# A change to a kernel

A Trainium2 kernel in raw Bass. Each change is traced through the code before it is run; then its result is given, and at the end why.

## The inputs

From the reference program:

~~~python
D_MODEL = 2048
BATCH = 1
SEQ = 256
DEPTH = 2
D_MIX = D_MODEL
HEAD_DIM = 128
N_HEADS_A = 8
N_HEADS_B = 8
D_A = N_HEADS_A * HEAD_DIM
D_B = N_HEADS_B * HEAD_DIM
IDX_HEADS = 16
IDX_DIM = 64
TOPK_MAX = 256
Q_BLOCK = 128
RET_CHUNK = 128
N_BUCKETS = 32
MAX_EXACT = 16
MAX_DISTANCE = 128
ROPE_BASE = 10000.0
EPS = 1e-6
IN_SIZES = (D_A, HEAD_DIM, HEAD_DIM, D_A, IDX_HEADS * IDX_DIM, IDX_DIM, IDX_HEADS, D_B, D_B, D_B, D_B)
N_IN = 2 * D_A + 2 * HEAD_DIM + IDX_HEADS * IDX_DIM + IDX_DIM + IDX_HEADS + 4 * D_B
DEPTH_2 = 1
PLE_DIM = 256
D_CONV = D_MODEL // 2
CONV_K = 3
D_REC = D_MODEL // 2
HG_HEAD_DIM = 128
HG_HEADS = D_REC // HG_HEAD_DIM
HG_VDIM = D_REC // HG_HEADS
CHUNK = 64
LB_FLOOR = 1e-30
IN_SPLITS = [D_CONV, D_CONV, D_CONV, D_CONV,
             D_REC, D_REC, D_REC, D_REC,
             D_MODEL, D_MODEL]
IN_COLS = sum(IN_SPLITS)
_drawn_inputs = setup_inputs
def setup_inputs(seed=0):
    out = dict(first_inputs(seed))
    for name, value in second_inputs(seed + 1).items():
        if name != "x":
            out[name + "_2"] = value
    return out
def setup_inputs(seed=0):
    import zlib
    import numpy as np
    out = dict(_drawn_inputs(seed))
    spreads = {}
    factors = {'q_norm_gain': 8.0,
     'k_norm_gain': 8.0,
     'ret_norm_gain': 4.968,
     'norm_mix_g_2': 4.236,
     'hg_norm_g_2': 64.0,
     'ple_norm_g_2': 64.0,
     'final_norm_g_2': 7.743,
     'p_2': 8.0,
     'w_ple_gate_2': 8.0,
     'w_ple_proj_2': 8.0}
    for name, (base, spread) in spreads.items():
        noise = np.random.default_rng([zlib.crc32(name.encode()), seed]).standard_normal(out[name].shape)
        drawn = base * np.exp(spread * noise) if base else spread * noise
        out[name] = __import__('jax').numpy.asarray(drawn.astype(out[name].dtype))
    for name, factor in factors.items():
        out[name] = (out[name] * factor).astype(out[name].dtype)
    return out
~~~

## The kernel

This version passes the check below. Parts that the changes do not touch are left out, as marked.

~~~python
from contextlib import ExitStack, contextmanager
import math
import numpy as np
import concourse.bass as bass
from concourse import mybir
F32 = mybir.dt.float32
F32R = mybir.dt.float32r
BF16 = mybir.dt.bfloat16
I32 = mybir.dt.int32
U8 = mybir.dt.uint8
ALU = mybir.AluOpType
ACT = mybir.ActivationFunctionType
AX = mybir.AxisListType.X
ds = bass.ds
P = 128
D = 2048
S = 256
# ... lines 18 to 20 left out
HD = 128
NH = 8
# ... lines 23 to 62 left out
LEVELS = 7
# ... lines 64 to 68 left out
def constants():
# ... lines 70 to 74 left out
    half = HD // 2
    k[:, C_INV:C_INV + half] = np.float32(10000.0) ** (-np.arange(half, dtype=np.float32) / np.float32(half))
    lg = np.log1p(-np.exp2(-5.0 - np.arange(NH)))
    for m in range(M):
        t = (m * P + r)[:, None]
        k[:, C_QG + m * NH:C_QG + (m + 1) * NH] = np.exp(lg[None, :] * t)
        k[:, C_KG + m * NH:C_KG + (m + 1) * NH] = np.exp(-lg[None, :] * t) * SCALE
# ... lines 82 to 86 left out
    for n in range(LEVELS):
# ... lines 88 to 92 left out
class Seen:
    def __init__(self, eng, sem, start=0):
        self.eng, self.sem, self.n, self.i, self.per, self.base = eng, sem, start, None, 0, 0
    def next(self, more=1):
        self.n += more
        return self.n + self.base if self.i is None else self.i * self.per + (self.base + self.n)
    def skip(self, n):
        self.n += n
    def ahead(self, n):
        v = self.next(n)
        self.n -= n
        return v
@contextmanager
def loop(eng, turns, per):
    with eng.Fori(0, turns) as i:
        for s, n in per.items():
            s.i, s.per, s.base, s.n = i, n, s.n, 0
        yield i
        for s, n in per.items():
            assert s.n == n, (s.sem, s.n, n)
            s.i, s.n, s.base = None, s.base + turns * n, 0
def bc(ap, n):
    return ap.unsqueeze(len(ap.shape)).broadcast_to([*ap.shape, n])
def build(nc, x, c, positions, rel_bias, norm_gain, w_mod, b_mod, w_in, q_norm_gain, k_norm_gain, ret_norm_gain,
# ... lines 117 to 119 left out
    with ctx:
# ... lines 121 to 127 left out
        proj = sb("proj", [P, M, 8192])
# ... lines 129 to 131 left out
        scr = sb("scr", [P, 6144])
# ... lines 133 to 137 left out
        lbc = sb("lbc", [P, 3 * NH])
        cs = proj[:, 1, N_IN + 384:N_IN + 640].rearrange("p (a m d) -> p a m d", a=2, m=M)
        xn = sb("xn", [P, 2, M, P])
# ... lines 141 to 151 left out
        macc = scr[:, 3072:5120].rearrange("p (b e n) -> p b e n", b=2, e=2)
# ... lines 153 to 155 left out
        rb_diag = proj[:, 0, 5600:5600 + KPG * NH]
# ... lines 157 to 175 left out
        bias = scr[:, 0:3072].rearrange("p (h k) -> p h k", h=NH)
        lb_s = scr[:, 3072:3840].rearrange("p (b k) -> p b k", b=2)
        lg = scr[:, 3840:4608].rearrange("p (b k) -> p b k", b=2)
        pt = scr[:, 4608:5376].rearrange("p (b k) -> p b k", b=2)
        qt = scr[:, 5376:5888].rearrange("p (b k) -> p b k", b=2)
        ttmp = scr[:, 5888:6144]
        ttmp2 = scr[:, 5632:6144].rearrange("p (b t) -> p b t", b=2)
        idx = proj[:, 0, N_IN + 304:N_IN + 688]
        kit = scr[:, 5888:6144]
        sq = scr[:, 5376:6016]
        rqt = scr[:, 4096:5120].rearrange("p (b w t) -> p b w t", b=2, w=2)
# ... lines 187 to 196 stand in the diff
        hax = scr[:, 5632:5760]
        hy = scr[:, 5888:6144].rearrange("p (m d) -> p m d", m=M)
# ... lines 199 to 206 stand in the diff
                       sv[:, :, 0, h - 1:h].broadcast_to([P, S // (2 * h), h]))
        def of_layer(l):
            return lambda k: (one(acol, l * KT + k), one(modc, l * 48 + k), l == 0)
        def of_outputs(l):
            return lambda k: (None if k < NH else v2("ret_norm_gain", l * NH + k - NH), None)
        acc = ctx.enter_context(nc.psum_tensor("acc", [P, 2, M, CH], F32))
        tps = ctx.enter_context(nc.psum_tensor("tps", [P, 2, CH], F32))
        sps = ctx.enter_context(nc.psum_tensor("sps", [P, 2, CH], F32))
# ... lines 215 to 305 left out
        hg_in = sem("hg_in")
        hg_turned = sem("hg_turned")
        hg_sig = sem("hg_sig")
        hg_f = sem("hg_f")
        hg_ln = sem("hg_ln")
        hg_w = sem("hg_w")
        hg_b = sem("hg_b")
        hg_d1 = sem("hg_d1")
        hg_d2 = sem("hg_d2")
        hg_x1 = sem("hg_x1")
        hg_x2 = sem("hg_x2")
# ... lines 317 to 319 left out
        hg_axr = sem("hg_axr")
        hg_o = sem("hg_o")
        hg_ss = sem("hg_ss")
        hg_y = sem("hg_y")
# ... lines 324 to 355 left out
        def _(sp):
# ... lines 357 to 360 left out
            for name, ap in (("c", c), ("norm_mix_g_2", norm_mix_g_2), ("hg_norm_g_2", hg_norm_g_2),
# ... lines 362 to 365 left out
                sp.dma_start(xn[o:o + k, 0, 0, :], ap.rearrange("l (k p) -> (l k) p", p=P)).then_inc(s_vec, 16)
            o, k = V2["conv_w_2"]
            sp.dma_start(xn[o:o + k, 0, 0, :], conv_w_2[0].rearrange("t (k p) -> (t k) p", p=P)).then_inc(s_vec, 16)
            sp.dma_start(scr[:, 5376:6016], levels.rearrange("p n t -> p (n t)")).then_inc(s_levels, 16)
            def pieces(src, col, n, width=CH, kts=4):
                for j in range(RAW):
                    sp.wait_ge(raw_read, free.next(2))
                    sp.dma_start(raw[:, j, 0:kts, 0:width], src(j, col, width)).then_inc(raw_landed[j], 16)
# ... lines 374 to 408 left out
        def _(pe):
# ... lines 410 to 418 left out
            def gemm(turns, halves, group, width=CH, side=None, side_per=None, mods=((), ()), late=None, drain=True,
# ... lines 420 to 497 left out
            pe.transpose(tps[:, 0, P:P + NV2], xn[0:NV2, 0, 0, :], ident[0:NV2, 0:NV2]).then_inc(vec_turned, 1)
# ... lines 499 to 571 left out
            def index_start(t, x, first):
                if x == 12:
                    pe.wait_ge(acc_taken, taken.ahead(1))
                    pe.wait_ge(k_ready, kr.next())
                    for m in range(M):
                        tr = pe.transpose(tps[:, 0, m * P:(m + 1) * P], xn[:, 0, m, :], ident)
# ... lines 578 to 589 left out
            def gate_and_keys(l, x):
# ... lines 591 to 593 left out
                if x == 10:
                    pe.wait_ge(gate_rows, gt.next())
                    pe.wait_ge(k_ready, kr.next())
                    for m in range(M):
                        tr = pe.transpose(tps[:, 0, S + m * P:S + (m + 1) * P], xn[:, 1, m, :], ident)
                    tr.then_inc(k_turned, 1)
            def heads(t, x, first):
# ... lines 601 to 605 left out
                for b in range(2):
                    if x % 8 == 0:
                        pe.wait_ge(qn_ready, qn.next())
                        for m in range(M):
                            tr = pe.transpose(tps[:, b, m * P:(m + 1) * P], xn[:, b, m, :], ident)
# ... lines 611 to 622 left out
                    if x % 8 == 7:
                        pe.wait_ge(pt_ready, ptr.next())
                        v = [proj[:, m, VA:VA + HD] for m in range(M)]
# ... lines 626 to 629 left out
            def retention(l, u):
# ... lines 631 to 633 left out
                for b in range(2):
                    h = 2 * p + b
                    if n == 0:
                        pe.wait_ge(rot_done, rd.next())
                        for w, col in enumerate((QB, KB)):
                            for m in range(M):
                                tr = pe.transpose(tps[:, b, w * S + m * P:w * S + (m + 1) * P],
                                                  proj[:, m, col + h * HD:col + (h + 1) * HD], ident)
# ... lines 642 to 650 left out
                    if n == 4:
                        pe.wait_ge(rst_ready, rs.next())
                        pe.wait_ge(acc_taken, 2 + (NCH + 1 + 4) * l + (12 if p < 2 else 13))
                        v = [proj[:, m, VB + h * HD:VB + (h + 1) * HD] for m in range(M)]
# ... lines 655 to 658 left out
            for l in range(DEPTH):
                pe.wait_ge(mod_taken, m_taken.ahead(1))
                gemm(1, chunk_halves(2), 8, mods=pair_mods(l, 0), **({"turned_x": True} if l == 0 else {"turning": 0}))
                gemm(1, chunk_halves(2), 8, mods=pair_mods(l, 2), side=index_start, drain=False)
                gemm(1, chunk_halves(2), 8, mods=pair_mods(l, 4), side=index, drain=False)
                gemm(1, chunk_halves(2), 8, mods=pair_mods(l, 6), side=lambda t, x, first: gate_and_keys(l, x), drain=False)
                gemm(2, chunk_halves(2), 8, mods=pair_mods(l, 8), late=macc_h, side=heads,
                     side_per={a: 4 for a in (qn, qtr, prb, ptr, yr)}, drain=False)
                gemm(1, chunk_halves(2), 8, side=lambda t, x, first: retention(l, x), drain=False)
# ... lines 668 to 674 stand in the diff
                    c0 = m * P
                    def score(lv, s0, t0, h, o):
                        return pe.matmul(o, wk[:, lv, c0 + s0:c0 + s0 + h], wk[:, lv, c0 + t0:c0 + t0 + h],
                                         start=True, stop=True)
                    region = [sps[:, r // 2, (r % 2 * 2 + m) * P:(r % 2 * 2 + m + 1) * P] for r in range(4)]
                    for r in range(4):
                        score(3 + r, 0, 0, P, region[r])
                    for lv in range(3):
                        h = 64 >> lv
                        for s0 in range(0, P, 2 * h):
                            score(lv, s0, s0 + h, h, region[0][s0:s0 + h, s0 + h:s0 + 2 * h])
                    pe.matmul(tps[:, 1, c0:c0 + P], hk[:, c0:c0 + P], hq[:, c0:c0 + P], start=True, stop=True)
                pe.matmul(tps[:, 0, 0:P], wk[:, LEVELS, 0:P], wk[:, LEVELS, P:S], start=True,
# ... lines 688 to 718 stand in the diff
                with loop(pe, 4, {cin: 2, cy: 2}):
                    for b in range(2):
                        pe.wait_ge(cv_in, cin.next())
                        pe.wait_ge(cv_y, cy.next())
                        for m in range(M):
                            pe.transpose(tps[:, b, m * P:(m + 1) * P], xn[:, b, m, :], ident)
                            tr = pe.transpose(tps[:, b, S + m * P:S + (m + 1) * P], lgc[:, b, m, :], ident)
                        tr.then_inc(cv_turned, 1)
            lgc = scr[:, 3584:4096].rearrange("p (b m d) -> p b m d", b=2, m=M)
# ... lines 728 to 734 stand in the diff
            conv()
            pe.wait_ge(cv_y, cy.ahead(2))
            pe.wait_ge(cv_lo, 2 + 8)
            gemm(4, chunk_halves(1), 4, turning=NH)
            gemm(2, chunk_halves(2), 8, turning=0)
            gemm(2, chunk_halves(2), 8, turning=0)
# ... lines 741 to 744 left out
        def _(act):
# ... lines 746 to 752 left out
            for kk in range(KPG):
                act.dma_start(rb_diag[NB * kk:NB * (kk + 1), NH * kk:NH * (kk + 1)], rel_bias).then_inc(s_rb, 16)
# ... lines 755 to 759 left out
            def link(ins):
                ins.then_inc(act_link, 1)
                act.wait_ge(act_link, linked.next())
            linked = Seen(act, act_link)
            def split(turns, nh, group, width=CH, halves=2, evac=None, side=None, side_per=None, mods=((), ()),
# ... lines 765 to 769 left out
                def body(t, first):
                    own_mods = mods[0] if first else mods[1]
                    for x in range(nh):
# ... lines 773 to 780 left out
                        act.activation(w_hi[:, x % SPL, :, 0:width],
                                       raw[:, j, 2 * (x % halves):2 * (x % halves) + 2, 0:width],
                                       ACT.Copy).then_inc(hi_ready, 1)
# ... lines 784 to 797 left out
                if turns > 1:
                    per = {slot_free: nh, results: nh if evac else 0, **(side_per or {})}
                    per.update({s: 16 * nh // (RAW * halves) + 16 * len(mods[1]) for s in landed})
                    with loop(act, turns - 1, per) as i:
# ... lines 802 to 806 left out
            def turn_tile(k, scale, bias, in_place=False):
                if in_place:
                    act.activation(ht_hi[:, k, :], xt(k), ACT.Identity, scale=scale, bias=bias).then_inc(turn_hi, 1)
                    return
                act.wait_ge(turned, t_out.next())
                kw = {n: v for n, v in (("scale", scale), ("bias", bias)) if v is not None}
                act.activation(ht_hi[:, k, :], tps[:, k % 2, 0:S], ACT.Copy if bias is None else ACT.Identity,
# ... lines 814 to 820 left out
            def row_root():
                act.wait_ge(row_summed, rsum.next())
                act.activation(st[:, 2:4], st[:, 0:2], ACT.Sqrt, bias=eps, scale=1.0 / D).then_inc(root_ready, 1)
            act.wait_ge(vec_turned, 1)
            link(act.activation(vcol[:, :], tps[:, 0, 0:P + NV2], ACT.Copy))
            act.activation(v2("c", 0, KT), v2("c", 0, KT), ACT.Silu).then_inc(vec_ready, 1)
            act.wait_ge(lb_stats, 1)
            act.activation(lb_t[:, 1, :], lb_t[:, 0, :], ACT.Exp).then_inc(lb_exp, 1)
# ... lines 829 to 832 left out
            def turned_rows(k):
                act.wait_ge(xt_turned, k // 2 + 1)
                act.activation(xt(k, 2), tps[:, 0, :], ACT.Copy).then_inc(xt_ready, 1)
            def scaled_rows():
                act.wait_ge(rstd_ready, 1)
                for m in range(M):
                    for e in range(2):
                        act.activation(xs[:, m, e * 1024:(e + 1) * 1024], xres[:, m, e * 1024:(e + 1) * 1024], ACT.Copy,
                                       scale=st[:, 22 + m:23 + m]).then_inc(xs_ready, 1)
            for n in range(24):
# ... lines 843 to 855 left out
                act.activation(o, o, ACT.Relu, bias=ones, scale=-1.0).then_inc(onehot_ready, 1)
                if n == 16 or n == 17:
                    act.wait_ge(onehot_used, 16)
                    act.activation(bias[:, :, (n - 16) * P:(n - 15) * P],
                                   bias_cols[n - 16].rearrange("p (k h) -> p h k", h=NH), ACT.Copy).then_inc(bias_ready, 1)
            act.wait_ge(onehot_used, 24)
            act.activation(bias[:, :, 2 * P:3 * P], bias_cols[0].rearrange("p (k h) -> p h k", h=NH),
                           ACT.Copy).then_inc(bias_ready, 1)
# ... lines 864 to 868 left out
            def to_proj(width=CH, func=ACT.Copy, base=0, step=CH):
                def evac(g, b):
                    act.activation(proj[:, :, ds(base + g * step, width)], acc[:, b, :, 0:width], func)\
                       .then_inc(acc_taken, 1)
                return evac
            for l in range(DEPTH):
# ... lines 875 to 880 left out
                def index_keys(t, x, first):
# ... lines 882 to 885 left out
                    if x == 15:
                        act.wait_ge(k_turned, ktn.next())
                        act.activation(kit, tps[:, 0, 0:S], ACT.Copy).then_inc(kt_ready, 1)
# ... lines 889 to 892 left out
                def index_queries():
                    act.wait_ge(qi_turned, qtn.next())
                    act.activation(qt, tps[:, 0, :].rearrange("p (b t) -> p b t", b=2), ACT.Copy).then_inc(qit_ready, 1)
# ... lines 896 to 900 left out
                def norms(t, x, first):
                    if x == 0 or x == 2:
                        index_relu()
                    if x == 4 or x == 13:
                        a, z = (4, 9) if x == 4 else (0, 4)
                        act.wait_ge(sums_ready, rr.next())
                        act.activation(st[:, 24:42].rearrange("p (m h) -> p m h", m=M)[:, :, a:z],
                                       st[:, 4:22].rearrange("p (m h) -> p m h", m=M)[:, :, a:z],
                                       ACT.Sqrt, bias=eps, scale=1.0 / HD).then_inc(root_ready, 1)
                    if x == 8:
                        act.wait_ge(gate_turned, gtu.next())
                        act.activation(ttmp[0:KT, P:2 * P], tps[0:KT, 0, 0:P], ACT.Copy).then_inc(gate_rows, 1)
# ... lines 913 to 917 left out
                    if x == 14:
                        act.wait_ge(k_turned, ktn.next())
                        act.activation(ktile, tps[:, 0, S:2 * S], ACT.Copy, scale=v2("k_norm_gain", l)).then_inc(kt_ready, 1)
                def probs_columns():
                    for b in range(2):
                        act.wait_ge(probs_turned, pbt.next())
                        act.activation(pt[:, b, :], tps[:, b, 0:384], ACT.Copy).then_inc(pt_ready, 1)
                def heads(t, x, first):
# ... lines 926 to 928 left out
                    if n == 4:
                        for b in range(2):
                            act.wait_ge(qn_turned, qnt.next())
                            act.activation(qt[:, b, :], tps[:, b, 0:S], ACT.Copy, scale=v2("q_norm_gain", l))\
                               .then_inc(qt_ready, 1)
                    if n == 7:
                        for b in range(2):
                            act.wait_ge(max_ready, mx.next())
                            act.activation(lg[:, b, 0:P], lg[:, b, 0:P], ACT.Exp, bias=st[:, 44 + 2 * b:45 + 2 * b],
                                           accum_out=st[:, 48 + 2 * b:49 + 2 * b])
                            act.activation(lg[:, b, P:384], lg[:, b, P:384], ACT.Exp, bias=st[:, 45 + 2 * b:46 + 2 * b],
                                           accum_out=st[:, 49 + 2 * b:50 + 2 * b]).then_inc(probs_ready, 1)
                def retention(u):
                    if u % 6 == 4 and u < 24:
                        for b in range(2):
                            act.wait_ge(rqk_turned, rqt_t.next())
                            act.activation(rqt[:, b, :, :], tps[:, b, :].rearrange("p (w t) -> p w t", w=2), ACT.Copy)\
                               .then_inc(rqt_ready, 1)
                    if u % 6 == 2 and u >= 8:
                        for b in range(2):
                            act.wait_ge(ret_out, rout.next())
                            for m in range(M):
                                q = C_QG + m * NH + 2 * (u // 6 - 1) + b
                                r = act.activation(ro[:, b, m, :], sps[:, b, m * P:(m + 1) * P], ACT.Copy,
                                                   scale=kst[:, q:q + 1])
# ... lines 954 to 965 left out
                split(2, 16, 8, evac=up8, mods=pair_mods(l, 8), side=heads, side_per={qnt: 4, mx: 4, pbt: 4}, prior=(ends, 1), flush=False)
# ... lines 967 to 986 left out
            hgt, hgf, hgd1, hgd2, hga, hgo = (Seen(act, s) for s in (hg_turned, hg_f, hg_d1, hg_d2, hg_a, hg_o))
            hgt.skip(1)
            def hgrn_cross():
                act.wait_ge(hg_a, hga.next())
                act.activation(hax, tps[:, 0, 0:P], ACT.Copy).then_inc(hg_axr, 1)
            def hgrn_squares():
                act.wait_ge(hg_o, hgo.next())
# ... lines 994 to 1023 stand in the diff
                if col == CONV:
                    def evac(g, b):
                        act.activation(cg2[:, :, ds(g * CH, CH)], acc[:, b, :, :], ACT.Copy).then_inc(acc_taken, 1)
                elif col >= GATES:
                    evac = to_proj(func=ACT.Sigmoid, base=4096)
                elif col >= REC:
                    evac = to_proj(func=ACT.Copy if col == REC + 1024 else ACT.Silu, base=col - REC)
                else:
                    evac = to_proj(func=ACT.Silu if col == W2_END else ACT.Copy, base=col - 1024)
                if col == GATES:
                    split(n // 2, 16, 8, evac=evac, side=hgrn, side_per={s: 2 for s in (hgt, hgf, hgd1, hgd2, hga, hgo)},
# ... lines 1035 to 1043 left out
            with loop(act, 4, {cvt: 2, cvc: 2}) as i:
                for b in range(2):
                    act.wait_ge(cv_turned, cvt.next())
                    act.activation(ut[:, b, 2:258], tps[:, b, 0:S], ACT.Copy).then_inc(cv_u, 1)
                for b in range(2):
                    act.wait_ge(cv_y, cvc.next())
                    act.activation(ht_hi[:, ds(2 * i + b, 1), :].rearrange("p a t -> p (a t)"), ct[:, b, :],
                                   ACT.Copy).then_inc(cv_hi, 1)
            split(4, 8, 4, turning=NH, scales=lambda k: (v2("hg_norm_g_2", k - NH), None))
# ... lines 1053 to 1062 left out
            split(2, 16, 8, evac=to_proj(func=ACT.Sigmoid), turning=0, scales=lambda k: (v2("ple_norm_g_2", k), None))
# ... lines 1064 to 1071 left out
        def _(dve):
# ... lines 1073 to 1079 left out
            dve.sem_inc(hg_y, 1)
            dve.sem_inc(cv_y, 2)
            dve.sem_inc(cv_lo, 2)
            linked = Seen(dve, dve_link)
            def link(ins):
                ins.then_inc(dve_link, 1)
                dve.wait_ge(dve_link, linked.next())
# ... lines 1087 to 1089 left out
            def split(turns, nh, group, width=CH, halves=2, evac=None, side=None, side_per=None, mods=((), ()),
# ... lines 1091 to 1098 left out
                def body(t, first):
                    own_mods, m0 = (mods[0], m_base) if first else (mods[1], m_base + len(mods[0]))
                    for x in range(nh):
# ... lines 1102 to 1106 left out
                        dve.tensor_tensor(w_lo[:, x % SPL, :, 0:width],
                                          raw[:, j, 2 * (x % halves):2 * (x % halves) + 2, 0:width],
                                          w_hi[:, x % SPL, :, 0:width].bitcast(F32), ALU.subtract).then_inc(raw_read, 1)
# ... lines 1110 to 1125 left out
                if turns > 1:
                    per = {hi: nh, results: nh if evac else 0, **(side_per or {})}
# ... lines 1128 to 1133 left out
                    with loop(dve, turns - 1, per) as i:
# ... lines 1135 to 1142 left out
            def turn_tile(k, scale, bias, in_place=False):
                dve.wait_ge(turn_hi, t_hi.next())
                b, h, o = k % 2, ht_hi[:, k, :].bitcast(F32), ht_lo[:, k, :]
                if bias is not None:
                    dve.wait_ge(turn_lo, t_lo.next())
                    src = xt(k) if in_place else tps[:, b, 0:S]
# ... lines 1149 to 1176 left out
            dve.tensor_tensor(lb_t[:, 0, :], lp, lp, ALU.subtract).then_inc(lb_stats, 1)
# ... lines 1178 to 1255 left out
            for l in range(DEPTH):
# ... lines 1257 to 1318 left out
                def outputs(col):
                    for b in range(2):
# ... lines 1321 to 1323 left out
                        for m in range(M):
                            g = proj[:, m, ds(col + b * HD, HD)]
# ... lines 1326 to 1328 left out
                def heads(t, x, first):
                    if x % 8 == 3 and not (first and x < 8):
                        outputs(t * (-4 * HD) + (GA + (4 if x > 8 else 10) * HD))
# ... lines 1332 to 1341 left out
                def retention(u):
                    if u % 6 == 0 and u >= 6:
                        for b in range(2):
# ... lines 1345 to 1348 left out
                            dve.scalar_tensor_tensor(rst[:, b, S:S + P], sps[:, b, S:S + P], kst[:, k + NH:k + NH + 1],
# ... lines 1350 to 1360 left out
                    if u % 6 == 4 and u >= 10:
                        dve.wait_ge(ret_root, rrt.next())
                        link(dve.reciprocal(st[:, 4:8], st[:, 0:4]))
                        for n in range(4):
                            col = VB + (2 * (u // 6 - 1) + n // 2) * HD
                            r = dve.tensor_scalar(proj[:, n % 2, col:col + HD], ro[:, n // 2, n % 2, :], mv[:, n, 0:1],
                                                  st[:, 4 + n:5 + n], ALU.subtract, ALU.mult)
# ... lines 1368 to 1378 left out
                split(2, 16, 8, mods=pair_mods(l, 8), late=macc_h, side=heads,
                      side_per={sc: 4, lbr: 4, prb: 4, ho: 4, linked: 8})
                def last_outputs(t, x, first):
# ... lines 1382 to 1384 left out
                    if x == 1:
                        outputs(GA + 2 * HD)
# ... lines 1387 to 1393 left out
                def gated(g, b):
                    dve.wait_ge(gate_bc, 16 * (l + 1))
                    dve.wait_ge(x_ready, xfree.next())
                    dve.tensor_tensor(proj[:, 1, b * 1024:(b + 1) * 1024].rearrange("p (m n) -> p m n", m=M),
                                      acc[:, b, :, :],
                                      proj[:, 0, ds(g * CH, CH)].unsqueeze(1).broadcast_to([P, M, CH]),
# ... lines 1400 to 1412 left out
            hsg, hln, hwr, har, hrt = (Seen(dve, s) for s in (hg_sig, hg_ln, hg_w, hg_a, hg_rstd))
            bsc = hb.rearrange("p (m t) -> p m t", m=M)
            lfs = hs[:, 0:S].rearrange("p (m t) -> p m t", m=M)
            def hgrn_merge():
                dve.wait_ge(hg_a, har.next())
                for r in range(5):
                    dve.sem_inc(dve_passed, 1)
                    src = (sps[:, r // 2, r % 2 * S:(r % 2 + 1) * S] if r < 4 else tps[:, 1, 0:S])\
                        .rearrange("p (m t) -> p m t", m=M)
                    o = dve.copy_predicated(hat, lvm[:, r, :].unsqueeze(1).broadcast_to([P, M, P]), src)
                    if r < 4:
                        link(o)
                o.then_inc(hg_at, 1)
            def hgrn_y(g):
                dve.wait_ge(hg_rstd, hrt.next())
                for m in range(M):
                    og = proj[:, m, ds(3072 + g * HD, HD)]
# ... lines 1430 to 1444 stand in the diff
                if n == 6:
                    dve.wait_ge(hg_ln, hln.next())
                    link(dve.tensor_tensor(hs[:, 0:S], hs[:, 0:S], hs[:, S:2 * S], ALU.add))
                    for m in range(M):
# ... lines 1449 to 1469 stand in the diff
                if col == GATES:
                    link(dve.memset(hat, 0.0))
                    split(n // 2, 16, 8, side=hgrn,
                          side_per={hsg: 2, hln: 2, hwr: 2, har: 2, hrt: 2, hbd: 2, linked: 12})
                else:
                    split(n // 2, 16, 8, side=hgrn_end if col == CONV else None, turning=0 if col == REC else None,
# ... lines 1476 to 1479 left out
            with loop(dve, 4, {cuu: 2, chh: 2, cll: 2, linked: 6}) as i:
                for b in range(2):
# ... lines 1482 to 1484 left out
                    link(dve.tensor_scalar(ct[:, b, :], ut[:, b, 2:258], cw[:, ds(16 + k, 1)], None, ALU.mult))
                    link(dve.scalar_tensor_tensor(ct[:, b, :], ut[:, b, 1:257], cw[:, ds(8 + k, 1)], ct[:, b, :],
                                                  ALU.mult, ALU.add))
                    link(dve.scalar_tensor_tensor(ct[:, b, :], ut[:, b, 0:256], cw[:, ds(k, 1)], ct[:, b, :],
                                                  ALU.mult, ALU.add))
                    dve.tensor_tensor(ct[:, b, :], ct[:, b, :], tps[:, b, S:2 * S], ALU.mult).then_inc(cv_y, 1)
                for b in range(2):
                    dve.wait_ge(cv_hi, chh.next())
                    at = ds(2 * i + b, 1)
                    dve.tensor_tensor(ht_lo[:, at, :].rearrange("p a t -> p (a t)"), ct[:, b, :],
                                      ht_hi[:, at, :].rearrange("p a t -> p (a t)").bitcast(F32),
                                      ALU.subtract).then_inc(cv_lo, 1)
            def merge(g, b):
                gt = proj[:, :, ds(4096 + b * 2048 + (g - b) * (CH // 2), CH)]
                dve.tensor_tensor(gt, acc[:, b, :, :], gt, ALU.mult).then_inc(acc_taken, 1)
            split(4, 8, 4, evac=merge, turning=NH, scales=lambda k: (v2("hg_norm_g_2", k - NH), None))
            def add_x(g, b):
                xs = xres[:, :, ds(g * CH, CH)]
# ... lines 1503 to 1525 left out
        def _(pool):
# ... lines 1527 to 1529 left out
            linked = Seen(pool, pool_link)
            def link(ins):
                ins.then_inc(pool_link, 1)
                pool.wait_ge(pool_link, linked.next())
# ... lines 1534 to 1540 left out
            def turn(n, make):
                with loop(pool, n, {xfree: 2}) as i:
                    for b in range(2):
                        pool.wait_ge(turned, xfree.next())
                        make(xn[:, b, :, :], 2 * i + b).then_inc(turn_in, 1)
            def x_tile(o, k):
                return pool.tensor_tensor(o, xres[:, :, ds(k * P, P)], bc(st[:, 22:24], P), ALU.mult)
            def proj_tile(col):
                return lambda o, k: pool.tensor_copy(o, proj[:, :, ds(col + k * P, P)])
# ... lines 1550 to 1555 left out
            for l in range(DEPTH):
# ... lines 1557 to 1561 left out
                for e in range(2):
                    r = pool.tensor_copy(xn[:, 0, :, 64 * e:64 * e + 64], proj[:, :, KI:KI + ID])
# ... lines 1564 to 1569 left out
                pool.tensor_tensor(xn[:, 1, :, :], proj[:, :, KA:KA + HD], bc(rs9[:, :, 8], HD), ALU.mult)\
# ... lines 1571 to 1580 left out
                with loop(pool, 2, {qnf: 4, lbf: 4}) as i:
                    for n in range(4):
                        h, b = i * -4 + (4 + n), n % 2
                        pool.wait_ge(qn_turned, qnf.next())
                        pool.tensor_tensor(xn[:, b, :, :], proj[:, :, ds(i * (-4 * HD) + (QA + (4 + n) * HD), HD)],
                                           rs9[:, :, ds(h, 1)].broadcast_to([P, M, HD]), ALU.mult).then_inc(qn_ready, 1)
                        pool.wait_ge(logits_ready, lbf.next())
                        pool.tensor_tensor(lb_s[:, b, :], bias[:, ds(h, 1), :].rearrange("p a k -> p (a k)"), mb,
# ... lines 1589 to 1593 left out
                cos, sin = (cs[:, a, :, :].unsqueeze(1).broadcast_to([P, 2, M, HD // 2]) for a in range(2))
                half = HD // 2
                with loop(pool, 4, {linked: 2, rdone: 2}) as i:
                    for b in range(2):
                        h = 2 * i + b
                        x1, x2 = qk[:, :, :, ds(h * HD, half)], qk[:, :, :, ds(h * HD + half, half)]
# ... lines 1600 to 1604 left out
                        pool.tensor_tensor(x1, t4[0], t4[1], ALU.subtract)
# ... lines 1606 to 1608 left out
                turn(NH // 2, proj_tile(GA))
# ... lines 1610 to 1612 left out
                turn(NH // 2, lambda o, k: pool.tensor_tensor(o, proj[:, :, ds(VB + k * P, P)], proj[:, :, ds(GB + k * P, P)],
# ... lines 1614 to 1620 left out
            pool.wait_ge(rstd_ready, rstd.next())
            turn(KT // 2, x_tile)
            hin, hbr, hwr, hss = (Seen(pool, s) for s in (hg_turned, hg_b, hg_w, hg_ss))
            pool.wait_ge(acc_taken, accs.next(4))
            accs.skip(12)
            def hgrn_scale():
# ... lines 1627 to 1650 stand in the diff
            lgc = scr[:, 3584:4096].rearrange("p (b m d) -> p b m d", b=2, m=M)
            with loop(pool, 4, {cvf: 2}) as i:
                for b in range(2):
                    k = 2 * i + b
                    pool.wait_ge(cv_turned, cvf.next())
                    pool.tensor_tensor(xn[:, b, :, :], cg2[:, :, ds(k * P, P)], proj[:, :, ds(1024 + k * P, P)], ALU.mult)
                    pool.tensor_tensor(lgc[:, b, :, :], proj[:, :, ds(k * P, P)], proj[:, :, ds(2048 + k * P, P)],
                                       ALU.mult).then_inc(cv_in, 1)
            pool.wait_ge(cv_turned, cvf.ahead(2))
            turn(NH // 2, proj_tile(3072))
            pool.wait_ge(acc_taken, accs.next(8))
            turn(KT // 2, lambda o, k: pool.tensor_tensor(o, proj[:, :, ds(4096 + k * P, P)], proj[:, :, ds(6144 + k * P, P)],
# ... lines 1663 to 1683 left out
~~~

## The check

Each version is built for the chip and then run in the instruction-level simulator with its race detector on. The run must end, and the outputs must be finite and agree with the reference within bounds. A version can fail by a data race, a semaphore race, a deadlock, NaN or inf, wrong values, a read of memory that it has not written, or a refusal by the build. The simulator fills memory that was never written with NaN and refuses most reads of bytes that still belong to an earlier tile.

## Change 1, to the kernel above

~~~diff
--- before.py
+++ after.py
@@ -187,10 +187,9 @@
         rst = scr[:, 5120:5888].rearrange("p (b k) -> p b k", b=2)
         ro = proj[:, 0, 0:512].rearrange("p (b m d) -> p b m d", b=2, m=M)
         rtmp = proj[:, 1, 0:1024].rearrange("p (a w d) -> p a w d", a=4, w=4)
-        wk = scr[:, 0:2048].rearrange("p (n t) -> p n t", t=S)
-        wq = scr[:, 2048:4096].rearrange("p (n t) -> p n t", t=S)
-        hq = scr[:, 4096:4352]
-        hk = scr[:, 4352:4608]
+        wks = [scr[:, b * 2048:(b + 1) * 2048].rearrange("p (n t) -> p n t", t=S) for b in range(2)]
+        hqs = [scr[:, 4096:4352], proj[:, 0, 0:S]]
+        hks = [scr[:, 4352:4608], proj[:, 1, 0:S]]
         hs = scr[:, 4608:5120]
         hb = scr[:, 5120:5376]
         hat = scr[:, 5376:5632].rearrange("p (m t) -> p m t", m=M)
@@ -199,8 +198,8 @@
         cg2 = scr[:, 0:2048].rearrange("p (m n) -> p m n", m=M)
         ut = scr[:, 2048:2048 + 2 * 258].rearrange("p (b t) -> p b t", b=2)
         ct = scr[:, 2560 + 8:2560 + 8 + 512].rearrange("p (b t) -> p b t", b=2)
-        def level_views(dst, src):
-            for n in range(LEVELS):
+        def level_views(dst, src, levels_of=range(LEVELS)):
+            for n in levels_of:
                 h = 64 >> n
                 dv, sv = (a.rearrange("p (n two t) -> p n two t", two=2, t=h) for a in (dst[:, n, :], src))
                 yield (n, (dv[:, :, 0, :], sv[:, :, 0, :]), (dv[:, :, 1, :], sv[:, :, 1, :]),
@@ -668,7 +667,9 @@
                 gemm(1, chunk_halves(1), 8, width=TAIL, side=lambda t, x, first: retention(l, 16 + x), drain=False)
                 gemm(2, chunk_halves(2), 8, mods=pair_mods(l, 15), turning=0)
             hin, hx1, hx2, hat_r, haxr, hyr = (Seen(pe, s) for s in (hg_in, hg_x1, hg_x2, hg_at, hg_axr, hg_y))
-            def hgrn_scores():
+            hsig = Seen(pe, hg_sig, 1)
+            def hgrn_scores(w):
+                wk, hk, hq = wks[w], hks[w], hqs[w]
                 pe.wait_ge(hg_x1, hx1.next())
                 pe.wait_ge(hg_x2, hx2.next())
                 for m in range(M):
@@ -688,31 +689,30 @@
                           stop=True).then_inc(hg_a, 1)
             def hgrn_out(g):
                 pe.wait_ge(hg_at, hat_r.next())
+                pe.wait_ge(hg_axr, haxr.next())
                 pe.wait_ge(hg_y, hyr.next())
                 v = [proj[:, m, ds(2048 + g * HD, HD)] for m in range(M)]
                 pe.matmul(tps[:, 1, S:S + P], hat[:, 0, :], v[0], start=True, stop=True)
                 pe.matmul(tps[:, 1, S + P:2 * S], hat[:, 1, :], v[1], start=True, stop=False)
                 pe.matmul(tps[:, 1, S + P:2 * S], hax, v[0], start=False, stop=True).then_inc(hg_o, 1)
             def hgrn(t, x, first):
-                g, n = 2 * t + x // 8, x % 8
+                g, n, c = 2 * t + x // 8, x % 8, x // 8
                 begin = first and x < 8
-                if n == 0 and not begin:
-                    hgrn_scores()
                 if n == 1:
-                    if not begin:
-                        pe.wait_ge(hg_axr, haxr.next())
                     pe.wait_ge(hg_in, hin.next())
                     for b in range(2):
                         for m in range(M):
                             tr = pe.transpose(tps[:, 0, b * S + m * P:b * S + (m + 1) * P], xn[:, b, m, :], ident)
                     tr.then_inc(hg_turned, 1)
-                if n == 4 and not begin:
+                if n == 3 and not begin:
+                    pe.wait_ge(hg_sig, hsig.next())
+                    hgrn_scores(1 - c)
+                if n == 7 and not begin:
                     hgrn_out(g - 1)
             def hgrn_end(t, x, first):
-                if x == 0:
-                    hgrn_scores()
-                if x == 4:
-                    pe.wait_ge(hg_axr, haxr.next())
+                if x == 3:
+                    hgrn_scores(1)
+                if x == 7:
                     hgrn_out(NH - 1)
             cin, cy = Seen(pe, cv_in), Seen(pe, cv_y)
             def conv():
@@ -728,7 +728,7 @@
             for col, n in W2_PARTS:
                 if col == GATES:
                     gemm(n // 2, chunk_halves(2), 8, side=hgrn, drain=False,
-                         side_per={s: 2 for s in (hin, hx1, hx2, hat_r, haxr, hyr)})
+                         side_per={s: 2 for s in (hin, hsig, hx1, hx2, hat_r, haxr, hyr)})
                 else:
                     gemm(n // 2, chunk_halves(2), 8, side=hgrn_end if col == CONV else None, drain=col == W2_END,
                          turning=0 if col == REC else None)
@@ -994,30 +994,34 @@
                 for m in range(M):
                     act.activation(hy[:, m, :], tps[:, 1, S + m * P:S + (m + 1) * P], ACT.Square,
                                    scale=HD ** -0.5, accum_out=st[:, m:m + 1]).then_inc(hg_ss, 1)
+            def hgrn_exp(w):
+                act.wait_ge(hg_d1, hgd1.next())
+                act.wait_ge(hg_d2, hgd2.next())
+                act.activation(wks[w], wks[w], ACT.Exp).then_inc(hg_w, 1)
             def hgrn(t, x, first):
-                n = x % 8
+                n, c = x % 8, x // 8
                 begin = first and x < 8
-                if n == 4 and not begin:
-                    hgrn_cross()
+                if n == 0 and not begin:
+                    hgrn_exp(1 - c)
+                if n == 3 and not first:
+                    hgrn_squares()
                 if n == 5:
                     act.wait_ge(hg_turned, hgt.next())
                     act.activation(hs[:, 0:S], tps[:, 0, S:2 * S], ACT.Sigmoid)
-                    act.activation(hk, tps[:, 0, S:2 * S], ACT.Sigmoid, scale=-1.0)
-                    act.activation(hq, tps[:, 0, 0:S], ACT.Copy).then_inc(hg_sig, 1)
+                    act.activation(hks[c], tps[:, 0, S:2 * S], ACT.Sigmoid, scale=-1.0)
+                    act.activation(hqs[c], tps[:, 0, 0:S], ACT.Copy).then_inc(hg_sig, 1)
                 if n == 6:
                     act.wait_ge(hg_f, hgf.next())
                     act.activation(hs, hs, ACT.Ln).then_inc(hg_ln, 1)
-                if n == 7:
-                    act.wait_ge(hg_d1, hgd1.next())
-                    act.wait_ge(hg_d2, hgd2.next())
-                    act.activation(wk, wk, ACT.Exp).then_inc(hg_w, 1)
-                    if not begin:
-                        hgrn_squares()
+                if n == 7 and not begin:
+                    hgrn_cross()
             def hgrn_end(t, x, first):
-                if x == 4:
+                if x == 0:
+                    hgrn_exp(1)
+                if x == 3 or x == 11:
+                    hgrn_squares()
+                if x == 7:
                     hgrn_cross()
-                if x == 7:
-                    hgrn_squares()
             ngroups = 2 + DEPTH * (NCH + 1 + 4)
             prior = None
             for col, n in W2_PARTS:
@@ -1430,15 +1434,28 @@
                     r = dve.scalar_tensor_tensor(og, tps[:, 1, S + m * P:S + (m + 1) * P], st[:, 4 + m:5 + m], og,
                                                  ALU.mult, ALU.mult)
                 r.then_inc(hg_y, 1)
+            def hgrn_products(w, part):
+                wk, hq = wks[w], hqs[w]
+                if part == 0:
+                    dve.wait_ge(hg_w, hwr.next())
+                for _, first_half, second, mid in level_views(wk, hq, range(4) if part == 0 else range(4, LEVELS)):
+                    dve.tensor_tensor(second[0], second[0], second[1], ALU.mult)
+                if part:
+                    dve.tensor_tensor(wk[:, LEVELS, P:S], wk[:, LEVELS, P:S], hq[:, P:S], ALU.mult).then_inc(hg_x2, 1)
             def hgrn(t, x, first):
-                g, n = 2 * t + x // 8, x % 8
+                g, n, c = 2 * t + x // 8, x % 8, x // 8
                 begin = first and x < 8
-                if n == 4 and not begin:
+                wk = wks[c]
+                if n == 0 and not first:
                     hgrn_merge()
+                if (n == 1 or n == 2) and not begin:
+                    hgrn_products(1 - c, n - 1)
+                if n == 4 and not first:
+                    hgrn_y(g - 2)
                 if n == 5:
                     dve.wait_ge(hg_sig, hsg.next())
                     one_lb, floor = lbc[:, ds(g, 1)], lbc[:, ds(NH + g, 1)]
-                    dve.tensor_scalar(hk, hk, one_lb, None, ALU.mult)
+                    dve.tensor_scalar(hks[c], hks[c], one_lb, None, ALU.mult)
                     link(dve.tensor_scalar(hb, hs[:, 0:S], one_lb, floor, ALU.mult, ALU.add))
                     dve.tensor_scalar(hs[:, 0:S], hb, 2.0 ** -60, None, ALU.max)
                     dve.tensor_scalar(hs[:, S:2 * S], hb, 2.0 ** -60, 2.0 ** 60, ALU.min, ALU.mult).then_inc(hg_f, 1)
@@ -1449,21 +1466,19 @@
                         r = dve.tensor_tensor_scan(bsc[:, m, :], ones128, lfs[:, m, :], 0.0, ALU.mult, ALU.add)
                     r.then_inc(hg_b, 1)
                     dve.wait_ge(hg_b, hbd.next())
-                    for _, first_half, second, mid in level_views(wk, hb):
+                    for _, first_half, second, mid in level_views(wk, hb, range(4)):
+                        dve.tensor_tensor(second[0], second[1], mid, ALU.subtract)
+                if n == 7:
+                    for _, first_half, second, mid in level_views(wk, hb, range(4, LEVELS)):
                         dve.tensor_tensor(second[0], second[1], mid, ALU.subtract)
                     dve.tensor_copy(wk[:, LEVELS, P:S], hb[:, P:S]).then_inc(hg_d2, 1)
-                if n == 7:
-                    dve.wait_ge(hg_w, hwr.next())
-                    for _, first_half, second, mid in level_views(wk, hq):
-                        dve.tensor_tensor(second[0], second[0], second[1], ALU.mult)
-                    dve.tensor_tensor(wk[:, LEVELS, P:S], wk[:, LEVELS, P:S], hq[:, P:S], ALU.mult).then_inc(hg_x2, 1)
-                if n == 7 and not begin:
-                    hgrn_y(g - 1)
             def hgrn_end(t, x, first):
-                if x == 4:
+                if x == 0 or x == 8:
                     hgrn_merge()
-                if x == 7:
-                    hgrn_y(NH - 1)
+                if x == 1 or x == 2:
+                    hgrn_products(1, x - 1)
+                if x == 4 or x == 12:
+                    hgrn_y(NH - 2 + x // 8)
             hbd = Seen(dve, hg_b)
             for col, n in W2_PARTS:
                 accs.skip(n)
@@ -1627,24 +1642,26 @@
                 pool.wait_ge(hg_ss, hss.next(2))
                 link(pool.tensor_tensor(st[:, 2:4], st[:, 0:2], eps.broadcast_to([P, M]), ALU.add))
                 pool.tensor_tensor(st[:, 4:6], st[:, 2:4], kst[:, C_PW:C_PW + 2], ALU.pow).then_inc(hg_rstd, 1)
-            def hgrn(g, first):
+            def hgrn_inputs(g):
                 pool.wait_ge(hg_turned, hin.next())
-                pool.tensor_copy(xn[:, 0, :, :], proj[:, :, ds(g * HD, HD)])
-                pool.tensor_copy(xn[:, 1, :, :], proj[:, :, ds(1024 + g * HD, HD)]).then_inc(hg_in, 1)
+                pool.tensor_copy(xn[:, 0, :, :], proj[:, :, g * HD:(g + 1) * HD])
+                pool.tensor_copy(xn[:, 1, :, :], proj[:, :, 1024 + g * HD:1024 + (g + 1) * HD]).then_inc(hg_in, 1)
+            hgrn_inputs(0)
+            for g in range(NH):
+                wk, hk = wks[g % 2], hks[g % 2]
                 pool.wait_ge(hg_b, hbr.next())
                 for _, first_half, second, mid in level_views(wk, hb):
                     pool.tensor_tensor(first_half[0], mid, first_half[1], ALU.subtract)
                 pool.tensor_tensor(wk[:, LEVELS, 0:P], hb[:, P - 1:P].broadcast_to([P, P]), hb[:, 0:P],
                                    ALU.subtract).then_inc(hg_d1, 1)
+                if g + 1 < NH:
+                    hgrn_inputs(g + 1)
                 pool.wait_ge(hg_w, hwr.next())
                 for _, first_half, second, mid in level_views(wk, hk):
                     pool.tensor_tensor(first_half[0], first_half[0], first_half[1], ALU.mult)
                 pool.tensor_tensor(wk[:, LEVELS, 0:P], wk[:, LEVELS, 0:P], hk[:, 0:P], ALU.mult).then_inc(hg_x1, 1)
-                if not first:
+                if g:
                     hgrn_scale()
-            hgrn(0, True)
-            with loop(pool, NH - 1, {hin: 1, hbr: 1, hwr: 1, hss: 2, linked: 1}) as i:
-                hgrn(i + 1, False)
             hgrn_scale()
             pool.wait_ge(acc_taken, accs.next(8))
             cvf = Seen(pool, cv_turned)
~~~

### Trace

1. Hunks in order.
- Views: `wks[0]`=scr 0:2048 and `wks[1]`=scr 2048:4096. `hqs[1]`/`hks[1]`=proj rows 0/1, columns 0:256.
- `level_views` gains a level range.
- PE: scores move from n=0 to n=3 behind a new `hg_sig` wait. `hgrn_out` moves from n=4 to n=7 and takes the `hg_axr` wait. `side_per` gains `hsig`.
- ACT: Exp moves to n=0 of the next group, squares to n=3 of the group after that, and cross to n=7.
- DVE: merge to n=0, products to n=1 and n=2, y to n=4, and differences split over n=6 and n=7.
- Pool: the loop is unrolled, and inputs for g+1 are issued before the `hg_w` wait.

2. Counts. GATES has 4 turns of two groups, the first outside the loop.
- PE first turn: `hin` 2, and one each of `hsig`, `hx1`, `hx2`, `hat_r`, `haxr`, `hyr`. Each later turn has 2 of all. `hgrn_end` supplies the eighth score and out.
- DVE first turn: one `hwr`, no merge, no y. Later turns have 2 each; the end has one product and two merges and ys.
- DVE links per later turn: merges 2x4, n=5 2x1, n=6 2x1, total 12, equal to `linked: 12`. ACT squares: 6 in the loop and 2 at the end, 8 in all. The loop assertions hold.

3. `Seen(pe, hg_sig, 1)` first waits for 2, at g=1, n=3, before scores of group 0. That is group 1's sigmoid, after ACT has emptied tps bank 0, which scores overwrite at `tps[:, 0, 0:P]`. Does PE x=11 waiting for ACT x=13 hang? The earlier code had PE at n=1 wait for ACT's cross at n=4, three steps ahead, so two steps ahead fit the same slots.

4. PE `hgrn_out(g-1)` at n=7 waits for `hg_at` of g-1. DVE supplies it at n=0 of g+1, one step ahead and, for x=15, in the next turn. The merge needs only `hg_a`, already issued at n=3. Whether DVE and ACT can enter the next turn first depends on left-out evacuation lines; the printed lines show no cycle.

5. Reuse of `wks`. Group g+2 writes after merge g at DVE n=0 of g+2, which waited for `hg_a`. Pool writes after `hg_b`, which follows. `hks[c]` is rewritten at ACT n=5 of g+2 after `hg_turned`; that transpose follows scores g on PE, where matmuls complete in order. Both are ordered.

6. `hqs[1]` and `hks[1]` cover the inputs of groups 0 and 1. ACT writes them first at g=1, n=5, after `hg_turned`, which follows `hg_in` for group 1, so Pool has copied both. Group 2 reads from column 256. Later parts evacuate over columns 0:256 only after the CONV part, whose cross waits for scores 7. These bytes are safe.

7. `wks[0]` against `cg2`: group 6 scores finish before ACT's cross 6, ahead of CONV evacuation. `wks[1]` against `ut`, `ct`, `lgc`: these come after the last scores in the printed code. Initialisation of `ut` columns 0:2 is left out.

8. `hb`, `hs`: ACT n=0 waits for `hg_d1` and `hg_d2` of the previous group, and its later `hg_sig` gates the DVE write of `hb`. `hat`: merge g-1 follows y(g-2), which implies `hg_o`. `hax`: cross g follows squares g-1. `st[0:2]`: squares g-1 needs out g-1, which waited for `hg_y` of g-2. All close.

9. PSUM by bank. `hgrn_scores` ends each m with `pe.matmul(tps[:, 1, c0:c0 + P], hk..., hq...)`, writing bank 1 of tps, columns 0:256. `hgrn_y` reads `tps[:, 1, S + m * P:...]`, columns 256:512 of that 2 KiB bank on the same partitions. Are they ordered? At g=2, PE n=3 runs scores 1, waiting for `hg_x1`>=2, `hg_x2`>=2 and `hg_sig`>=3. DVE incremented `hg_x2` at n=2 and runs y(0) at n=4, later on its queue. Pool increments `hg_x1` for group 1 before scale 0, so that does not imply y(0). `hg_sig` 3 comes from ACT n=5; ACT's squares 0 at n=3 precede it, but no printed ACT wait there depends on DVE y(0).

10. Could the weight pipeline order it? A low-part wait for PE step 3 covers DVE sides only through step 2, or step 3 at most. y sits at step 4. The `hg_y` wait comes later, at PE n=7, for the byte overlap. Nothing printed orders y(0) with scores 1.

11. Earlier, y was at DVE n=7 and scores at PE n=0 of the next group. A low-part wait at that step, in left-out lines, could order DVE's preceding side. So the passing version does not settle how same-bank pairs are judged, and the move may remove the cover.

12. The end is weaker. `hgrn_end` on PE at x=3 calls `hgrn_scores(1)` with no `hsig` wait. Its `hg_x1` and `hg_x2` values are 8. ACT runs squares 6 at x=3, after its high part for step 3, reading tps bank 1. DVE runs y(6) at x=4. Neither is implied by `hg_x1` or `hg_x2` of group 7, so PE's write to bank 1 is unordered with both reads.

13. The Trainium skill's PSUM page states that TensorE writing and VectorE or ScalarE reading one bank and quadrant at once collide even at disjoint columns, and that guarding must be by bank. Byte disjointness does not close this.

14. Weighing. Counts, SBUF reuse and operands close. The cross-turn wait in step 4 is possible trouble in unseen lines, but no cycle is shown. The bank 1 overlap of scores with y, and with squares 6 at the end, is unordered in the printed lines. In time, y would probably finish before the late bank 1 matmul, so only a checker that works from ordering would catch it. The forecast is a PSUM bank race, with a real chance of a pass if same-bank disjoint bytes are judged by timing or bytes.

Verdict before the run: it fails with a data race (chance of passing: 48 in 100).

### Result

The version failed with a data race.

~~~text
PsumBankConflict: PSUM bank conflict (core 0): PE WRITE(tps) and the earlier DVE READ(tps) both use PSUM bank 5, partitions 0-31, and nothing orders them: the earlier instruction is DVE instruction #1402 and engine PE is only synchronized with DVE instructions through #1399.
Prior Instruction I-14988 : DVE TensorScalarPtr out=[dt.float32@proj_set:R[DVE_tmp_14986][[16384, 128], [1, 128]]] in=[dt.float32@tps_set+896:[[1024, 128], [1, 128]], dt.float32@st_set+5:[[64, 128], [1, 1]], dt.float32@proj_set:R[DVE_tmp_14986][[16384, 128], [1, 128]]] op0=AluOpType.mult reverse0=False op1=AluOpType.mult reverse1=False apply_transpose=False is_tensor_scalar_addr=False is_scalar_tensor_tensor=True is_tensor_tensor_scan=False negate_second_output=False  update:S[hg_y]++1
Current Instruction I-7424 :  PE Matmult out=[dt.float32@tps_set+512:[[1024, 128], [1, 128]]] in=[dt.float32@proj_set:[[16384, 128], [1, 128]], dt.float32@proj_set+8192:[[16384, 128], [1, 128]]] start_tensor_calc=True stop_tensor_calc=True tile_size=(128, 128) tile_position=(0, 0) 
~~~

## Trying a fix

Step 9 found it: the PE write at tps offset 512, fed by `hqs[1]` and `hks[1]`, is `hgrn_scores(1)`. DVE #1402 is the m=1 read in `hgrn_y`, at offset 896, and PE is synchronized only through #1399. The `hg_y` wait comes four steps later, in `hgrn_out`.

~~~diff
--- before.py
+++ after.py
@@ -673,4 +673,5 @@
                 pe.wait_ge(hg_x1, hx1.next())
                 pe.wait_ge(hg_x2, hx2.next())
+                pe.wait_ge(hg_y, hyr.next())
                 for m in range(M):
                     c0 = m * P
@@ -691,5 +692,4 @@
                 pe.wait_ge(hg_at, hat_r.next())
                 pe.wait_ge(hg_axr, haxr.next())
-                pe.wait_ge(hg_y, hyr.next())
                 v = [proj[:, m, ds(2048 + g * HD, HD)] for m in range(M)]
                 pe.matmul(tps[:, 1, S:S + P], hat[:, 0, :], v[0], start=True, stop=True)
~~~

Scores g-1 now wait for y(g-2), which follows squares g-2, so both bank 1 readers are ordered, also at the end. `hyr` keeps one wait in the first turn and two per later turn, and `hgrn_out` stays behind it. PE step 3 now waits for DVE step 4; the message shows DVE there before this matmul, so a cycle is unlikely. A fault later in the run, around the crossing into the CONV part, is the main risk. Chance of passing: 75 in 100.

The patched version passed the check.

The pass confirms that `hg_y` before the scores closes the reported conflict without a deadlock; the patched version was not run on a chip. The patch cures the fault. It gives up the overlap of y(g-2) with scores g-1, those into `sps` included, and with the PE work queued behind them. The forecast's "both bank 1 readers" is false: `hgrn_merge` reads `tps[:, 1, 0:S]` too, already ordered by `hg_x2`.

## Why change 1 failed

The rule is that accesses by two different engines to one PSUM bank and 32-partition quadrant must be ordered, disjoint columns included; here it is a PE write after an earlier DVE read. It comes from the Trainium skill's PSUM page, which says that a TensorE write and a VectorE read overlapping in one bank and quadrant collide; on a chip, if the two met in time, the read could return wrong data and the run report an error. Before the change y stood at DVE n=7 and the scores at PE n=0 of the next group. `hg_x2` was raised before y there too, so the cover likely came from low-part waits in left-out lines.

The trace in hindsight. The forecast was right. Step 9 decided it: it named y(0) against scores 1 in bank 1 of tps and tested all three waits. Step 13 supplied the by-bank rule.

The result settles the doubt of steps 11 and 14: same-bank, disjoint-column accesses are refused for lack of order. Step 10 rested on left-out low-part waits, and the message agrees with it. Step 14's "would probably finish before" was a guess.

Step 12's second fault at the end was not reached, and its ACT order rested partly on left-out lines. The patched version lacks it: scores 7 waits for `hg_y` 8, after y(6), which follows squares 6 through `hg_ss` and `hg_rstd`. The cross-turn wait of step 4 made no deadlock in the patched version.

To carry over. When a PE write into PSUM is moved to another pipeline step, list every DVE and ACT access, read or write, to the same bank and quadrant, disjoint columns included. For each one that comes earlier, find the wait before the PE write that covers it; for each one that comes later, find the wait that holds it behind the PE write.
